# A change to a kernel

A Trainium2 kernel in Tile for eight cores. Each change is traced through the code before it is run; then its result is given, and at the end why.

## The inputs

From the reference program:

~~~python
D_MODEL = 1024
BATCH = 1
SEQ = 1024
DEPTH = 1
CHUNK = 64
D_MIX = D_MODEL
M_HEADS = 4
M_WIDTH = D_MIX // 2
M_HEAD_DIM = M_WIDTH // M_HEADS
CONV_K = 4
A_HEAD_DIM = 64
A_WIDTH = D_MIX - M_WIDTH
A_HEADS = A_WIDTH // A_HEAD_DIM
A_KV_HEADS = 2
A_GROUPS = A_HEADS // A_KV_HEADS
WINDOW = 128
W_CHUNKS = WINDOW // CHUNK
REL_BUCKETS = 32
REL_MAX_DIST = 128
N_GROUPS = 4
EXPERTS_PER_GROUP = 4
N_EXPERTS = N_GROUPS * EXPERTS_PER_GROUP
TOP_K_INNER = 2
D_EXPERT = 512
RMS_EPS = 1e-6
PROJ_SIZES = (M_WIDTH, M_WIDTH, M_WIDTH, M_WIDTH, M_HEADS, M_HEADS,
              A_WIDTH, A_KV_HEADS * A_HEAD_DIM, A_KV_HEADS * A_HEAD_DIM)
PROJ_WIDTH = sum(PROJ_SIZES)
F_GATE_OFFSET = 4 * M_WIDTH + M_HEADS
kernel_name = "hymba_mlstm_swa_sink_hier_moe"
_drawn_inputs = setup_float32
def setup_float32(seed: int = 0) -> dict:
    key = jax.random.key(0)
    ks = jax.random.split(key, 20)
    f32 = jnp.float32
    nrm = lambda k, shape, sc: jax.random.normal(k, shape, f32) * sc
    b_in = nrm(ks[2], (DEPTH, PROJ_WIDTH), 0.02)
    b_in = b_in.at[:, F_GATE_OFFSET:F_GATE_OFFSET + M_HEADS].add(jnp.linspace(3.0, 6.0, M_HEADS))
    return {
        "x": nrm(ks[0], (BATCH, SEQ, D_MODEL), 1.0),
        "norm_mix": 1.0 + nrm(ks[1], (DEPTH, D_MODEL), 0.02),
        "w_in": nrm(ks[3], (DEPTH, D_MODEL, PROJ_WIDTH), D_MODEL ** -0.5),
        "b_in": b_in,
        "conv_qk": nrm(ks[4], (DEPTH, CONV_K, 2 * M_WIDTH), CONV_K ** -0.5),
        "mlstm_norm": 1.0 + nrm(ks[5], (DEPTH, M_WIDTH), 0.02),
        "sinks": nrm(ks[6], (DEPTH, A_HEADS), 0.5),
        "rel_bias": nrm(ks[7], (REL_BUCKETS, A_HEADS), 0.5),
        "w_out": nrm(ks[8], (DEPTH, D_MIX, D_MODEL), D_MIX ** -0.5),
        "norm_ffn": 1.0 + nrm(ks[9], (DEPTH, D_MODEL), 0.02),
        "w_grp": nrm(ks[10], (DEPTH, D_MODEL, N_GROUPS), D_MODEL ** -0.5),
        "b_grp": nrm(ks[11], (DEPTH, N_GROUPS), 0.01),
        "w_er": nrm(ks[12], (DEPTH, D_MODEL, N_EXPERTS), D_MODEL ** -0.5),
        "b_er": nrm(ks[13], (DEPTH, N_EXPERTS), 0.01),
        "w_gate": nrm(ks[14], (DEPTH, N_EXPERTS, D_MODEL, D_EXPERT), D_MODEL ** -0.5),
        "w_up": nrm(ks[15], (DEPTH, N_EXPERTS, D_MODEL, D_EXPERT), D_MODEL ** -0.5),
        "w_down": nrm(ks[16], (DEPTH, N_EXPERTS, D_EXPERT, D_MODEL), D_EXPERT ** -0.5),
        "norm_final": 1.0 + nrm(ks[17], (D_MODEL,), 0.02),
    }
def setup_float32(seed=0):
    import zlib
    import numpy as np
    out = dict(_drawn_inputs(seed))
    spreads = {}
    factors = {'mlstm_norm': 3.302,
     'sinks': 8.0,
     'b_grp': 15.47,
     'b_er': 20.486,
     'norm_final': 8.258,
     'norm_ffn': 3.346}
    for name, (base, spread) in spreads.items():
        noise = np.random.default_rng([zlib.crc32(name.encode()), seed]).standard_normal(out[name].shape)
        drawn = base * np.exp(spread * noise) if base else spread * noise
        out[name] = __import__('jax').numpy.asarray(drawn.astype(out[name].dtype))
    for name, factor in factors.items():
        out[name] = (out[name] * factor).astype(out[name].dtype)
    return out
def setup_inputs():
    return {k: jnp.asarray(v).astype(jnp.bfloat16) for k, v in setup_float32(0).items()}
~~~

## The kernel

This version passes the check below. Parts that the changes do not touch are left out, as marked.

~~~python
import numpy as np
import ml_dtypes
import concourse.bass as bass
from concourse import mybir
from concourse.replica_groups import PhysicalAddress, get_dma_mask_from_physical, logical_to_physical_core_id
from concourse.kernels.custom_comms.mesh import tile_mesh_allgather_device, tile_mesh_alltoall_device
BF = mybir.dt.bfloat16
F32 = mybir.dt.float32
F16 = mybir.dt.float16
U32 = mybir.dt.uint32
AF = mybir.ActivationFunctionType
ALU = mybir.AluOpType
AX = mybir.AxisListType
G = [list(range(8))]
EIGHT = ("core_a", "core_b", "hbm")
NEG = -1.0e30
NW = 3
KAPPA = 0.25 * 128.0 ** -0.5
def input_shard_spec():
    return {
        "rel_bias": (None, ("core_a", "core_b")),
        "sinks": (None, ("core_a", "core_b")),
    }
def _buckets():
    def small(n):
        if n < 8:
            return n
        for lim, b in ((12, 8), (16, 9), (23, 10), (32, 11), (46, 12), (64, 13), (91, 14)):
            if n < lim:
                return b
        return 15
    return [small(abs(i - 191)) + (16 if i > 191 else 0) for i in range(320)]
def _consts():
    b = np.zeros((128, 352), np.float32)
    b[:, 0:128] = np.eye(128)
    b[:, 128:256] = (np.arange(128)[:, None] < np.arange(128)[None, :])
    b[:, 256:320] = np.arange(64)
    b[:, 320:336] = np.arange(16)
    b[:, 336:352] = np.arange(16) // 4
    oh = np.zeros((32, 320), np.float32)
    for i, k in enumerate(_buckets()):
        oh[k, i] = 1.0
    pt = np.zeros((8, 128, 2), np.float32)
    for p in range(8):
        pt[p, :, 0] = p % 2
        pt[p, :, 1] = 0.0 if p % 2 else NEG
    bf = ml_dtypes.bfloat16
    return b.astype(bf), oh.astype(bf), pt
def kernel(tc, ins, outs):
    nc = tc.nc
    V, S, T, PL, SY = nc.vector, nc.scalar, nc.tensor, nc.gpsimd, nc.sync
    cb_np, oh_np, pt_np = _consts()
    cb_d = nc.inline_tensor(cb_np, name="cb")
    oh_d = nc.inline_tensor(oh_np, name="oh")
    pt_d = nc.inline_tensor(pt_np, name="ptab")
    bias_d = nc.dram_tensor("bias_scr", [128, 2, 320], F32)
    pid = nc.partition_id()
    half = pid % 2
    head = pid // 2
    kvh = pid // 4
    x_d = ins["x"][0]
    with tc.sbuf_pool(name="sb", bufs=1) as sb, tc.psum_pool(name="ps", bufs=8) as pp, \
            tc.sbuf_pool(name="wk", bufs=2) as wk:
        from contextlib import ExitStack
        es_a = ExitStack()
        es_b = ExitStack()
        PERS = {"iou", "rbf", "onesq", "cbs", "rows", "cfs", "xown", "nffb", "nfin", "wo", "wg0", "wg1", "wu0", "wu1", "wd0", "wd1", "onesf",
                "onesb", "epst", "cols", "rb", "wr", "wrf", "mra", "mrm"}
        es_1 = ExitStack()
        P1 = {"xa0", "xa1", "xa2", "xa3", "xh", "wqk", "wtl", "dg", "Rb", "bbc", "ball"} | {f"xh{k}" for k in range(8)} | {f"xl{k}" for k in range(8)}
        cur = [es_a.enter_context(tc.sbuf_pool(name="pa", bufs=1))]
        pa1 = es_1.enter_context(tc.sbuf_pool(name="pa1", bufs=1))
        def mk(name, shape, dt=F32):
            return (sb if name in PERS else pa1 if name in P1 else cur[0]).tile(shape, dt, name=name, tag=name)
        def ps(shape=(128, 512), dt=F32):
            return pp.tile(list(shape), dt, name="psb", tag="psb")
        S.preload_act_table_set("natural_log_exp_and_others")
        cb = mk("cbs", [128, 352], BF)
        SY.dma_start(out=cb[:], in_=cb_d[:, :])
        identb, ut = cb[:, 0:128], cb[:, 128:256]
        xt_ = []
        for j in range(4):
            t = mk(f"xa{j}", [128, 1024], BF)
            SY.dma_start(out=t[:], in_=x_d[bass.ds(half * 512 + 128 * j, 128), :])
            xt_.append(t)
        xh = mk("xh", [128, 1024], BF)
        SY.dma_start(out=xh[:], in_=x_d[bass.ds(half * 384, 128), :])
        xs = [xh] + xt_
        rows = mk("rows", [32, 128], BF)
        SY.dma_start(out=rows[0:8, :], in_=ins["norm_mix"][0].rearrange("(a b) -> a b", b=128))
        SY.dma_start(out=rows[8:16, :], in_=ins["norm_ffn"][0].rearrange("(a b) -> a b", b=128))
        SY.dma_start(out=rows[16:20, :], in_=ins["mlstm_norm"][0].rearrange("(a b) -> a b", b=128))
        SY.dma_start(out=rows[20:22, :], in_=ins["b_in"][0, 0:1024].rearrange("(a b) -> a b", b=512)[:, bass.ds(head * 128, 128)])
        SY.dma_start(out=rows[22:26, :], in_=ins["conv_qk"][0, :, bass.ds(head * 128, 128)])
        SY.dma_start(out=rows[26:30, :], in_=ins["conv_qk"][0, :, bass.ds(head * 128 + 512, 128)])
        ball = mk("ball", [1, 2824], BF)
        SY.dma_start(out=ball[:], in_=ins["b_in"][:, :])
        oh = mk("ohs", [32, 320], BF)
        SY.dma_start(out=oh[:], in_=oh_d[:, :])
        relb = mk("relb", [32, 2], BF)
        SY.dma_start(out=relb[:], in_=ins["rel_bias"][:, :])
        w_d = ins["w_in"][0].rearrange("(k p) c -> p k c", p=128)
        wqk = mk("wqk", [128, 8, 256], BF)
        wtl = mk("wtl", [128, 8, 520], BF)
        SY.dma_start(out=wtl[:, :, 0:128], in_=w_d[:, :, bass.ds(head * 128 + 1024, 128)])
        SY.dma_start(out=wtl[:, :, 128:136], in_=w_d[:, :, 2048:2056])
        SY.dma_start(out=wqk[:, :, 128:256], in_=w_d[:, :, bass.ds(head * 128 + 512, 128)])
        SY.dma_start(out=wqk[:, :, 0:128], in_=w_d[:, :, bass.ds(head * 128, 128)])
        SY.dma_start(out=wtl[:, :, 136:264], in_=w_d[:, :, bass.ds(head * 128 + 2056, 128)])
        SY.dma_start(out=wtl[:, :, 264:328], in_=w_d[:, :, bass.ds(kvh * 64 + 2568, 64)])
        SY.dma_start(out=wtl[:, :, 328:392], in_=w_d[:, :, bass.ds(kvh * 64 + 2696, 64)])
        SY.dma_start(out=wtl[:, :, 392:520], in_=w_d[:, :, bass.ds(head * 128 + 1536, 128)])
        flag = mk("flag", [128, 2], F32)
        SY.dma_start(out=flag[:], in_=pt_d[bass.ds(pid, 1), :, :].rearrange("a p c -> (a p) c"))
        sink = mk("sink", [128, 2], BF)
        SY.dma_start(out=sink[:], in_=ins["sinks"][:, :].to_broadcast([128, 2]))
        xown = mk("xown", [128, 1024], BF)
        wr = mk("wr", [128, 8, 20], BF)
        rb = mk("rb", [128, 20], BF)
        nffb = mk("nffb", [128, 1024], BF)
        nfin = mk("nfin", [128, 1024], BF)
        es_m = ExitStack()
        es_m.enter_context(tc.manual_schedule(engines={mybir.EngineType.SP, mybir.EngineType.PE, mybir.EngineType.Activation, mybir.EngineType.DVE}))
        onesf = mk("onesf", [128, 128], F32)
        V.memset(onesf[:], 1.0)
        onesq = mk("onesq", [128, 128], BF)
        PL.memset(onesq[:], 1.0)
        onesb = mk("onesb", [1, 128], BF)
        V.memset(onesb[:], 1.0)
# ... lines 130 to 133 left out
        fum = mk("fum", [65, 512], F32)
        PL.memset(fum[:], 0.0)
        sel3 = mk("sel3", [65, 3], F32)
        PL.memset(sel3[:], 0.0)
        for n in range(3):
            PL.memset(sel3[32 * n:32 * n + 1, n:n + 1], 1.0)
        one5 = mk("one512", [1, 512], F32)
        PL.memset(one5[:], 1.0)
        cf = mk("cfs", [128, 224], F32)
        PL.tensor_copy(cf[:, 0:128], cb[:, 0:128])
        PL.tensor_copy(cf[:, 128:224], cb[:, 256:352])
        identf, iota64, iota16, grp16 = cf[:, 0:128], cf[:, 128:192], cf[:, 192:208], cf[:, 208:224]
        iou = mk("iou", [128, 32], U32)
        PL.tensor_copy(iou[:], cb[:, 320:352])
        wrf = mk("wrf", [128, 8, 24], F32)
        PL.memset(wrf[:], 0.0)
        rbf = mk("rbf", [128, 24], F32)
        PL.memset(rbf[:], -3.0e38)
        id16 = mk("id16", [128, 128], F16)
        PL.tensor_copy(id16[:], cb[:, 0:128])
        ss = mk("ss", [128, 5], F32)
        for t in (1, 2, 3, 4, 0):
            j = wk.tile([128, 1024], BF, name="junk")
            if t in (2, 4):
                V.scalar_tensor_tensor(j[:], xs[t][:], 1.0, xs[t][:], ALU.mult, ALU.mult, accum_out=ss[:, t:t + 1])
            else:
                S.activation(j[:], xs[t][:], AF.Square, accum_out=ss[:, t:t + 1])
        rstd = mk("rstd", [128, 5], F32)
        S.activation(rstd[:], ss[:], AF.Ln, bias=eps, scale=1.0 / 1024)
        S.activation(rstd[:], rstd[:], AF.Exp, scale=-0.5)
        cps = ps([128, 32], BF)
        T.transpose(cps[:, 0:30], rows[0:30, :], identb[0:30, 0:30])
        cols = mk("cols", [128, 32], F32)
        V.tensor_copy(cols[:, 0:30], cps[:, 0:30])
# ... lines 168 to 171 left out
        for o, n, src in bofs:
            V.tensor_copy(brow[:, o:o + n], ball[:, src:src + n] if isinstance(src, int) else ball[:, bass.ds(src, n)])
        xh_, xl_ = [], []
        tps = {}
        def xtrans(k):
            p = ps([128, 640], BF)
            for t in range(5):
                T.transpose(p[:, t * 128:(t + 1) * 128], xs[t][:, k * 128:(k + 1) * 128], identb)
            tps[k] = p
        wmp = ps()
        for _ in range(24):
            T.matmul(wmp[:, 0:128], identb, identb, start=True, stop=True)
        xtrans(0)
        xtrans(1)
        dg = mk("dg", [128, 5, 128], F32)
        V.tensor_tensor(dg[:], identf.rearrange("p (a c) -> p a c", a=1).to_broadcast([128, 5, 128]),
                        rstd[:].rearrange("p (a c) -> p a c", c=1).to_broadcast([128, 5, 128]), ALU.mult)
        Rb = mk("Rb", [128, 640], F32)
        pr = [ps(), ps()]
        T.matmul(pr[0][:, 0:384], onesf[:], dg[:, 0:3, :].rearrange("p a c -> p (a c)"), start=True, stop=True)
        T.matmul(pr[1][:, 0:256], onesf[:], dg[:, 3:5, :].rearrange("p a c -> p (a c)"), start=True, stop=True)
        S.copy(Rb[:, 0:384], pr[0][:, 0:384])
# ... lines 194 to 201 left out
        BW = SY.dma_start(out=bias_d[:, :, :], in_=bsk[:])
# ... lines 203 to 207 left out
        SY.dma_start(out=bias[:], in_=bass.AP(bias_d, 127, [[639, 128], [320, 2], [1, 192]]))
        SY.dma_start(out=xown[:], in_=x_d.rearrange("(a s) d -> s a d", s=8)[bass.ds(pid, 1), :, :].rearrange("s a d -> (s a) d"))
        SY.dma_start(out=rb[:, 0:4], in_=ins["b_grp"][:, :].to_broadcast([128, 4]))
        SY.dma_start(out=rb[:, 4:20], in_=ins["b_er"][:, :].to_broadcast([128, 16]))
        SY.dma_start(out=wr[:, :, 0:4], in_=ins["w_grp"][0].rearrange("(k p) c -> p k c", p=128))
        SY.dma_start(out=wr[:, :, 4:20], in_=ins["w_er"][0].rearrange("(k p) c -> p k c", p=128))
        SY.dma_start(out=nffb[:], in_=ins["norm_ffn"][:, :].to_broadcast([128, 1024]))
        wg, wu, wd = [], [], []
        def load_expert(e, after=None):
            for nm, lst, shp, src in (("wg", wg, [128, 8, 512], "w_gate"), ("wu", wu, [128, 8, 512], "w_up"), ("wd", wd, [128, 4, 1024], "w_down")):
                t = mk(f"{nm}{e}", shp, BF)
                d = SY.dma_start(out=t[:], in_=ins[src][0, bass.ds(pid * 2 + e, 1)].rearrange("a (k p) f -> p (a k) f", p=128))
                if after is not None:
                    tc.add_manual_dep(d.ins, after.ins.name, mybir.DependencyInfo(mybir.DependencyClass.Sync, mybir.DependencyReason.DATA), reason="late weights")
                lst.append(t)
            return d
# ... lines 224 to 234 left out
        pv = [ps([128, 2, 136]), ps([128, 2, 136])]
        def mm1(k):
            hl = (xh_[k], xl_[k])
            for t in range(4):
                for i in range(2):
                    if k == 0 and i == 0 and t % 2 == 0:
                        T.matmul(pv[t // 2][:], onesb[:], brow[:, 0:136].rearrange("p (a c) -> p a c", a=1).to_broadcast([1, 2, 136]), start=True, stop=False)
                    T.matmul(pv[t // 2][:, t % 2, :], hl[i][:, 128 + t * 128:256 + t * 128], wtl[:, k, 0:136], start=False, stop=(k == 7 and i == 1 and t % 2 == 1))
            for c in (1, 0):
                w = wqk[:, k, c * 128:(c + 1) * 128]
                for i in range(2):
                    T.matmul(pqk[c][:], w, hl[i][:, 128:640], start=(k == 0 and i == 0), stop=(k == 7 and i == 1))
        tmps = {}
        def lo_part(k):
            (PL if k % 2 else V).tensor_sub(xl_[k][:], tmps[k][:], xh_[k][:])
        for k in range(8):
            tmps[k] = wk.tile([128, 640], F32, name="xtmp", bufs=3)
# ... lines 252 to 287 left out
        V.tensor_scalar(pre[0][:, 0:3], pre[0][:, 0:3], flag[:, 0:1], None, ALU.mult)
        def cw(c, j):
            return cols[:, 22 + 4 * c + j:23 + 4 * c + j]
        def conv(c):
            for j in range(1, 4):
                V.scalar_tensor_tensor(cvs[c][:], pre[c][:, j:j + 512], cw(c, j), cvs[c][:], ALU.mult, ALU.add)
# ... lines 294 to 299 left out
        za = [mk(f"za{t}", [128, 2, 256], F16) for t in range(3)]
        def zt(t):
            return za[2][:, 0, :] if t == 0 else za[(t - 1) // 2][:, (t - 1) % 2, :]
        def att_proj(ts):
            p = ps([128, 2, 256])
            c0 = 264 if ts[0] == 0 else 136
            n = len(ts)
            T.matmul(p[:, 0:n, 0:392 - c0], onesb[:], brow[:, c0:392].rearrange("p (a c) -> p a c", a=1).to_broadcast([1, n, 392 - c0]), start=True, stop=False)
            for m, t in enumerate(ts):
                for k in range(8):
                    T.matmul(p[:, m, 0:392 - c0], xh_[k][:, t * 128:(t + 1) * 128], wtl[:, k, c0:392], start=False, stop=(k == 7 and m == n - 1))
            return p
# ... lines 312 to 337 left out
        for t in range(4):
            T.transpose(pk[:, t * 128:(t + 1) * 128], kT[:, t * 128:(t + 1) * 128], identf)
        def conv_step(c, j):
            V.scalar_tensor_tensor(cvs[c][:], pre[c][:, j:j + 512], cw(c, j), cvs[c][:], ALU.mult, ALU.add)
        conv_step(0, 1)
# ... lines 343 to 352 left out
        pq = pp.tile([64, 2, 512], F16, name="psq", tag="psb")
# ... lines 354 to 358 left out
        pkk = pp.tile([64, 640], F16, name="pskk", tag="psb")
# ... lines 360 to 364 left out
        T.matmul(po_[:], onesb[:], brow[:, 392:520].rearrange("p (a c) -> p a c", a=1).to_broadcast([1, 4, 128]), start=True, stop=False)
        def o_proj(t):
            sl = slice(128 + t * 128, 256 + t * 128)
            for k in range(8):
                for i in range(2):
                    T.matmul(po_[:, t, :], (xh_[k], xl_[k])[i][:, sl], wtl[:, k, 392:520], start=False, stop=(k == 7 and i == 1 and t == 3))
# ... lines 371 to 378 left out
        PT = mk("PTa", [128, 8, 256], F16)
        psc = {}
        def score_mm(i):
            psc[i] = ps([128, 2, 192])
            for h in range(2):
                T.matmul(psc[i][:, h, :], aqT[:, h, i * 128:(i + 1) * 128], akT[:, 64 + 128 * i:256 + 128 * i], start=True, stop=True)
        def score_add(i):
            V.scalar_tensor_tensor(sc[:, 2 * i:2 * i + 2, :], psc[i][:], 0.125, (bias0 if i == 0 else bias)[:], ALU.mult, ALU.add)
        def row_max(b):
            r = slice(4 * b, 4 * b + 4)
            mxb = mx[:, 2 * b:2 * b + 2, :].rearrange("p a b -> p (a b)")
            V.tensor_reduce(mxb, sc[:, r, :], AX.X, ALU.max)
            V.tensor_max(mxb, mxb, sinkf[:, 2 * b:2 * b + 2, :].rearrange("p a b -> p (a b)"))
            V.tensor_scalar(nmx[:, r], mxb, -1.0, None, ALU.mult)
            V.tensor_add(es[:, r], sinkf[:, 2 * b:2 * b + 2, :].rearrange("p a b -> p (a b)"), nmx[:, r])
        def soft_exp(b):
            for g in range(4 * b, 4 * b + 4):
                S.activation(Pm[:, g, 64:256], sc[:, g, :], AF.Exp, bias=nmx[:, g:g + 1], accum_out=sm[:, g:g + 1])
# ... lines 397 to 423 left out
        D = []
# ... lines 425 to 431 left out
        to = cvs[1][:].rearrange("p (a c) -> p a c", a=4)
# ... lines 433 to 436 left out
        es_1.close()
        cur[0] = es_a.enter_context(tc.sbuf_pool(name="pa2", bufs=1, reuse_waits="tile"))
        PL.tensor_tensor(wrf[:, :, 0:4], wr[:, :, 0:4], nf_c.rearrange("p (a c) -> p a c", c=1).to_broadcast([128, 8, 4]), ALU.mult)
        PL.tensor_tensor(wrf[:, :, 8:24], wr[:, :, 4:20], nf_c.rearrange("p (a c) -> p a c", c=1).to_broadcast([128, 8, 16]), ALU.mult)
        PL.tensor_copy(rbf[:, 0:4], rb[:, 0:4])
        PL.tensor_copy(rbf[:, 8:24], rb[:, 4:20])
        def w_mm(b):
            w = 512 - 128 * b
            p = ps()
            T.matmul(p[:, 0:w], kT[:, b * 128:(b + 1) * 128], qT[:, b * 128:512], start=True, stop=True)
            t = mk(f"W{b}", [128, w], F32)
            V.tensor_mul(t[:], p[:, 0:w], D[b][:])
            Wt.append(t)
        def pt_mm(i):
            p = pp.tile([128, 2, 256], F16, name="pspt", tag="psb")
            for h in range(2):
                for u in range(2):
                    T.transpose(p[:, h, u * 128:(u + 1) * 128], Pm[:, 2 * i + h, u * 128:(u + 1) * 128], id16[:])
            (S.copy if i % 2 else V.tensor_copy)(PT[:, 2 * i:2 * i + 2, :], p[:])
# ... lines 456 to 462 left out
        pn = [ps(), ps()]
        def intra(j):
            o = pn[j // 2][:, (j % 2) * 129:(j % 2) * 129 + 129]
            for b in range(j + 1):
                T.matmul(o, Wt[b][:, (j - b) * 128:(j - b + 1) * 128], vaug[:, b, :], start=(b == 0), stop=(b == j))
# ... lines 468 to 506 left out
        for j in range(4):
            jk = wk.tile([128, 128], F32, name="jk")
# ... lines 509 to 523 left out
        load_expert(1, mixw)
        SY.dma_start(out=nfin[:], in_=ins["norm_final"].rearrange("(a d) -> a d", a=1).to_broadcast([128, 1024]))
        mrm = mk("mrm", [64, 8, 128], F32)
        tile_mesh_alltoall_device(tc, mrm[:], mixm[:], "R (q S) i f -> S (i q) R f", replica_groups=G, stream="mixm")
        es_a.close()
        cur[0] = es_b.enter_context(tc.sbuf_pool(name="pb", bufs=1, reuse_waits="tile"))
        wk2 = es_b.enter_context(tc.sbuf_pool(name="wk2", bufs=2, reuse_waits="tile"))
        po2 = [ps(), ps()]
        for hf in range(2):
            T.matmul(po2[hf][:], identb, xown[:, hf * 512:(hf + 1) * 512], start=True, stop=False)
        for part, mr in ((1, mra), (0, mrm)):
            mTh = mk(f"mTh{part}", [128, 4, 128], BF)
            mTl = mk(f"mTl{part}", [128, 4, 128], BF)
            p = ps([128, 4, 128])
            for h in range(4):
                for hf in range(2):
                    T.transpose(p[:, h, hf * 64:(hf + 1) * 64], mr[:, 2 * h + hf, :], identf[0:64, 0:64])
            if part == 0:
                tm = mk("tm", [128, 4, 128], F32)
                V.tensor_tensor(tm[:], p[:], ml_c.rearrange("p (a o) -> p a o", o=1).to_broadcast([128, 4, 128]), ALU.mult)
                S.copy(mTh[:], tm[:])
                V.tensor_sub(mTl[:], tm[:], mTh[:])
            else:
                S.copy(mTh[:], p[:])
                V.tensor_sub(mTl[:], p[:], mTh[:])
            for i, mt in enumerate((mTh, mTl)):
                for k in range(4):
                    for hf in range(2):
                        T.matmul(po2[hf][:], mt[:, k, :], wo[:, 4 * part + k, hf * 512:(hf + 1) * 512], start=False, stop=(part == 0 and k == 3 and i == 1))
        x1 = mk("x1", [128, 1024], F32)
        V.tensor_copy(x1[:, 0:512], po2[0][:])
        S.copy(x1[:, 512:1024], po2[1][:])
        hw = mk("hw", [128, 1024], F32)
        PL.tensor_mul(hw[:, 0:512], x1[:, 0:512], nffb[:, 0:512])
        PL.tensor_mul(hw[:, 512:1024], x1[:, 512:1024], nffb[:, 512:1024])
        xnT = mk("xnT", [128, 8, 128], F32)
        for hb in range(2):
            p = ps([128, 4, 128])
            for k in range(4):
                T.transpose(p[:, k, :], x1[:, (4 * hb + k) * 128:(4 * hb + k + 1) * 128], identf)
            (S.copy if hb else V.tensor_copy)(xnT[:, 4 * hb:4 * hb + 4, :], p[:])
        s2 = mk("s2", [128, 4], F32)
        j = wk2.tile([128, 1024], F32, name="junkf", bufs=1)
        S.activation(j[:], x1[:], AF.Square, accum_out=s2[:, 0:1])
        S.activation(s2[:, 1:2], s2[:, 0:1], AF.Ln, bias=eps, scale=1.0 / 1024)
        S.activation(s2[:, 1:2], s2[:, 1:2], AF.Exp, scale=-0.5)
# ... lines 570 to 573 left out
        lg = mk("lg", [128, 24], F32)
        V.scalar_tensor_tensor(lg[:], p[:, 0:24], r2, rbf[:], ALU.mult, ALU.add)
        hn2 = mk("hn2", [128, 1024], BF)
        S.activation(hn2[:], hw[:], AF.Copy, scale=r2)
# ... lines 578 to 582 left out
        V.tensor_tensor(sel[:], iou[:, 16:32], gidx[:, 0:1].to_broadcast([128, 16]), ALU.not_equal)
        V.scalar_tensor_tensor(sel[:], sel[:], -3.0e38, lg[:, 8:24], ALU.mult, ALU.add)
        e8 = mk("e8", [128, 8], F32)
        eidx = mk("eidx", [128, 8], U32)
        V.max(e8[:], sel[:])
        V.max_index(eidx[:], e8[:], sel[:])
        A = mk("A", [128, 2, 16], F32)
# ... lines 590 to 593 left out
        p = ps()
        T.matmul(p[:, 0:16], ut, Ab[:], start=True, stop=True)
        rk = mk("rk", [128, 16], F32)
        V.scalar_tensor_tensor(rk[:], p[:, 0:16], 1.0, Ab[:], ALU.add, ALU.mult)
        NS = 16 * NW
        rke = rk[:].rearrange("p (s e o) -> p e s o", e=2, o=1)
        Pk = [mk(f"Pk{e}", [128, 8, NS], BF) for e in range(2)]
        for e in range(2):
            V.tensor_tensor(Pk[e][:], rke[:, e].to_broadcast([128, 8, NS]),
                            iota64[:, 1:NS + 1].rearrange("p (o c) -> p o c", o=1).to_broadcast([128, 8, NS]), ALU.is_equal)
        pg = mk("pg", [128, 4], F32)
        V.tensor_scalar(pg[:, 3:4], g8[:, 0:1], -1.0, None, ALU.mult)
        ge = mk("ge", [128, 4], F32)
        S.activation(ge[:], lg[:, 0:4], AF.Exp, bias=pg[:, 3:4], accum_out=pg[:, 0:1])
        w2 = mk("w2", [128, 4], F32)
        V.tensor_sub(w2[:, 0:1], e8[:, 1:2], e8[:, 0:1])
        S.activation(w2[:, 1:2], w2[:, 0:1], AF.Exp)
        pn = ps()
        T.matmul(pn[:, 0:16], onesq[:], Ab[:], start=True, stop=True)
        cnt = mk("cnt", [16, 16], F32)
        S.copy(cnt[:], pn[0:16, 0:16])
        cntr = mk("cntr", [16, 8, 2], F32)
        tile_mesh_alltoall_device(tc, cntr[:], cnt[:].rearrange("p (s e) -> p s e", e=2), replica_groups=G, stream="cnt")
        rcv = []
        for e in range(2):
            snd = mk(f"snd{e}", [128, 8, 8, NS], BF)
            for k in range(8):
                p = ps([128, 8, NS])
                T.matmul(p[:], hn2[:, k * 128:(k + 1) * 128], Pk[e][:], start=True, stop=True)
                (S.copy if k % 2 else V.tensor_copy)(snd[:, :, k, :], p[:])
            r = mk(f"rcv{e}", [128, 8, 8, NS], BF)
            tile_mesh_alltoall_device(tc, r[:].rearrange("p r k c -> p r (k c)"), snd[:].rearrange("p r k c -> p r (k c)"), replica_groups=G, stream=f"x{e}")
            rcv.append(r)
        Pg = mk("Pg", [128, 2, NW, 8, 16], BF)
        V.tensor_scalar(w2[:, 2:3], w2[:, 1:2], 1.0, None, ALU.add)
        V.tensor_mul(w2[:, 2:3], w2[:, 2:3], pg[:, 0:1])
        V.reciprocal(w2[:, 2:3], w2[:, 2:3])
        V.tensor_mul(w2[:, 3:4], w2[:, 2:3], w2[:, 1:2])
        gw = mk("gw", [128, 16], F32)
        V.tensor_scalar(gw[:], A[:, 0, :], w2[:, 2:3], None, ALU.mult)
        V.scalar_tensor_tensor(gw[:], A[:, 1, :], w2[:, 3:4], gw[:], ALU.mult, ALU.add)
        gwe = gw[:].rearrange("p (s e o) -> p e s o", e=2, o=1)
        for e in range(2):
            for w in range(NW):
                V.tensor_tensor(Pg[:, e, w], Pk[e][:, :, w * 16:(w + 1) * 16], gwe[:, e].to_broadcast([128, 8, 16]), ALU.mult)
        PTm = mk("PTm", [128, 2 * NW, 128], BF)
        for g in range(2 * NW):
            p = ps([128, 128], BF)
            T.transpose(p[:], Pg[:, g // NW, g % NW].rearrange("p s c -> p (s c)"), identb)
            (S.copy if g % 2 else V.tensor_copy)(PTm[:, g, :], p[:])
        cmx = mk("cmx", [16, 2], F32)
        V.tensor_reduce(cmx[:], cntr[:].rearrange("p r e -> p e r"), AX.X, ALU.max)
        cmi = mk("cmi", [16, 4], U32)
        V.tensor_copy(cmi[:, 0:2], cmx[:])
        V.tensor_reduce(cmx[0:1, 0:1], cnt[0:1, :], AX.X, ALU.max)
        V.tensor_copy(cmi[0:1, 2:3], cmx[0:1, 0:1])
        ENG3 = (mybir.EngineType.PE, mybir.EngineType.Activation, mybir.EngineType.DVE)
        need = [nc.values_load(cmi[0:1, e:e + 1], engines=ENG3, min_val=0, max_val=128) for e in range(2)]
        ysb = [mk(f"ysb{e}", [128, NW, 1024], BF) for e in range(2)]
        yrc = [mk(f"yrc{e}", [128, NW, 1024], BF) for e in range(2)]
        for e in range(2):
            PL.memset(ysb[e][:, 2:NW, :], 0.0)
        def ffn(e, w0, nw):
            n = nw * 128
            hT = wk2.tile([128, 4, nw, 8, 16], BF, name=f"hT{nw}")
            for f in range(4):
                pgt, pup = ps([128, 8, nw * 16]), ps([128, 8, nw * 16])
                for pt, wt in ((pgt, wg[e]), (pup, wu[e])):
                    for k in range(8):
                        T.matmul(pt[:], wt[:, k, f * 128:(f + 1) * 128], rcv[e][:, :, k, w0 * 16:(w0 + nw) * 16], start=(k == 0), stop=(k == 7))
                sg = wk2.tile([128, 8, nw * 16], F32, name=f"sg{nw}")
                S.activation(sg[:], pgt[:], AF.Silu)
                V.tensor_mul(hT[:, f].rearrange("p w r c -> p r w c"), sg[:].rearrange("p r (w c) -> p r w c", c=16),
                             pup[:].rearrange("p r (w c) -> p r w c", c=16))
            pd = [[ps() for hf in range(2)] for w in range(nw)]
            for f in range(4):
                for w in range(nw):
                    for hf in range(2):
                        T.matmul(pd[w][hf][:], hT[:, f, w].rearrange("p r c -> p (r c)"), wd[e][:, f, hf * 512:(hf + 1) * 512], start=(f == 0), stop=(f == 3))
            for w in range(nw):
                for hf in range(2):
                    (S.copy if hf else V.tensor_copy)(ysb[e][:, w0 + w, hf * 512:(hf + 1) * 512], pd[w][hf][:])
        po3 = [ps(), ps()]
        def combine(e):
            for w in range(NW):
                for hf in range(2):
                    T.matmul(po3[hf][:], PTm[:, e * NW + w, :], yrc[e][:, w, hf * 512:(hf + 1) * 512], start=(e == 0 and w == 0), stop=(e == 1 and w == NW - 1))
        for e in range(2):
            ffn(e, 0, 2)
            for w in range(2, NW):
                with tc.If(need[e] > 16 * w):
                    ffn(e, w, 1)
            tile_mesh_alltoall_device(tc, yrc[e][:], ysb[e][:], "R (S c) g f -> S (R c) g f", replica_groups=G, stream=f"y{e}")
        H = (slice(0, 512), slice(512, 1024))
        over = nc.values_load(cmi[0:1, 2:3], engines=ENG3 + (mybir.EngineType.SP,), min_val=0, max_val=128)
        with tc.If(over > NS):
            gov = mk("gov", [128, 16], F32)
            V.tensor_scalar(gov[:], rk[:], float(NS) + 0.5, None, ALU.is_ge)
            V.tensor_mul(gov[:], gov[:], gw[:])
            hn2T = cur[0].tile([128, 8, 128], BF, name="hn2T", tag="snd1")
            for k in range(8):
                p = ps([128, 128], BF)
                T.transpose(p[:], hn2[:, k * 128:(k + 1) * 128], identb)
                V.tensor_copy(hn2T[:, k, :], p[:])
            cni = mk("cni", [1, 16], U32)
            V.tensor_copy(cni[:], cnt[0:1, :])
            for ex in range(16):
              mine = nc.values_load(cni[0:1, ex:ex + 1], engines=ENG3 + (mybir.EngineType.SP,), min_val=0, max_val=128)
              with tc.If(mine > NS):
                SY.dma_start(out=wg[0][:], in_=ins["w_gate"][0, ex].rearrange("(k p) f -> p k f", p=128))
                SY.dma_start(out=wu[0][:], in_=ins["w_up"][0, ex].rearrange("(k p) f -> p k f", p=128))
                SY.dma_start(out=wd[0][:], in_=ins["w_down"][0, ex].rearrange("(k p) f -> p k f", p=128))
                hO = wk2.tile([128, 4, 128], BF, name="hO")
                for f in range(4):
                    pgt, pup = ps(), ps()
                    for pt, wt in ((pgt, wg[0]), (pup, wu[0])):
                        for k in range(8):
                            T.matmul(pt[:, 0:128], wt[:, k, f * 128:(f + 1) * 128], hn2T[:, k, :], start=(k == 0), stop=(k == 7))
                    sg = wk2.tile([128, 8, 16], F32, name="sg1")
                    sgf = sg[:].rearrange("p r c -> p (r c)")
                    S.activation(sgf, pgt[:, 0:128], AF.Silu)
                    V.tensor_mul(hO[:, f, :], sgf, pup[:, 0:128])
                for hf in range(2):
                    p = ps()
                    for f in range(4):
                        T.matmul(p[:], hO[:, f, :], wd[0][:, f, H[hf]], start=(f == 0), stop=(f == 3))
                    V.scalar_tensor_tensor(x1[:, H[hf]], p[:], gov[:, ex:ex + 1], x1[:, H[hf]], ALU.mult, ALU.add)
        S.preload_act_table_set("natural_log_exp_and_others")
        combine(0)
        combine(1)
        x2 = mk("x2", [128, 1024], F32)
        for hf in range(2):
            V.tensor_add(x2[:, H[hf]], po3[hf][:], x1[:, H[hf]])
        s3 = mk("s3", [128, 4], F32)
        xf = cur[0].tile([128, 1024], F32, name="xf", tag="snd0")
        for hf in range(2):
            j = wk2.tile([128, 512], F32, name="jf", bufs=1)
            S.activation(j[:], x2[:, H[hf]], AF.Square, accum_out=s3[:, hf:hf + 1])
            V.tensor_mul(xf[:, H[hf]], x2[:, H[hf]], nfin[:, H[hf]])
        V.tensor_add(s3[:, 2:3], s3[:, 0:1], s3[:, 1:2])
        S.activation(s3[:, 3:4], s3[:, 2:3], AF.Ln, bias=eps, scale=1.0 / 1024)
        S.activation(s3[:, 3:4], s3[:, 3:4], AF.Exp, scale=-0.5)
        ob = mk("ob", [128, 1024], BF)
        S.activation(ob[:, H[0]], xf[:, H[0]], AF.Copy, scale=s3[:, 3:4])
        V.tensor_scalar(ob[:, H[1]], xf[:, H[1]], s3[:, 3:4], None, ALU.mult)
        oa = [cur[0].tile([128, n, 1024], BF, name=f"oall{g}", tag=f"oall{g}") for g, n in enumerate((3, 4))]
        with tc.collective(replica_groups=G, shared_outs=[oa[0][:], oa[1][:]], sems=2, stream="out") as cc:
            for arm in tc.SwitchCoreId([mybir.EngineType.Pool], n=256):
                me = int(arm.logical)
                base = me - me % 8
                root = logical_to_physical_core_id(base, arm.node_id_4)
                dst = PhysicalAddress.from_phys(root, node_id=arm.node_id_4)
                def mask(r):
                    return get_dma_mask_from_physical(logical_to_physical_core_id(base + r, arm.node_id_4), root)
                r = me - base
                if r:
                    g = 0 if r < 4 else 1
                    cc.remote_dma(oa[g][:, r - 1 - 3 * g, :], ob[:], remote_sem=cc.sems[g], pid=dst.pnc, routing_id=dst.rid, dma_engine_mask=mask(r))
                else:
                    cc.wait_entry_barrier(synchronizes=[])
                    for g, rr in enumerate((range(1, 4), range(4, 8))):
                        cc.wait_inc(cc.sems[g], sum(bin(mask(r)).count("1") for r in rr), acquire=[oa[g][:]])
        with tc.If(pid == 0):
            out_v = outs[0][0].rearrange("(a r) d -> a r d", r=8)
            SY.dma_start(out=out_v[:, 0:1, :], in_=ob[:].rearrange("p (a d) -> p a d", a=1))
            SY.dma_start(out=out_v[:, 1:4, :], in_=oa[0][:])
            SY.dma_start(out=out_v[:, 4:8, :], in_=oa[1][:])
        es_m.close()
        es_b.close()
~~~

## The check

Each version is built for the chip and then run in the instruction-level simulator with its race detector on. The run must end, and the outputs must be finite and agree with the reference within bounds. A version can fail by a data race, a semaphore race, a deadlock, NaN or inf, wrong values, a read of memory that it has not written, or a refusal by the build. The simulator fills memory that was never written with NaN and refuses most reads of bytes that still belong to an earlier tile. Tile gives a tile its slot at its first write; tiles of one tag take their slots in the order in which the code first writes them, while other ready work may be reordered; a deadlock over slots is found when the kernel is built.

## Change 1, to the kernel above

~~~diff
--- before.py
+++ after.py
@@ -636,11 +636,6 @@
         for e in range(2):
             for w in range(NW):
                 V.tensor_tensor(Pg[:, e, w], Pk[e][:, :, w * 16:(w + 1) * 16], gwe[:, e].to_broadcast([128, 8, 16]), ALU.mult)
-        PTm = mk("PTm", [128, 2 * NW, 128], BF)
-        for g in range(2 * NW):
-            p = ps([128, 128], BF)
-            T.transpose(p[:], Pg[:, g // NW, g % NW].rearrange("p s c -> p (s c)"), identb)
-            (S.copy if g % 2 else V.tensor_copy)(PTm[:, g, :], p[:])
         cmx = mk("cmx", [16, 2], F32)
         V.tensor_reduce(cmx[:], cntr[:].rearrange("p r e -> p e r"), AX.X, ALU.max)
         cmi = mk("cmi", [16, 4], U32)
@@ -648,11 +643,14 @@
         V.tensor_reduce(cmx[0:1, 0:1], cnt[0:1, :], AX.X, ALU.max)
         V.tensor_copy(cmi[0:1, 2:3], cmx[0:1, 0:1])
         ENG3 = (mybir.EngineType.PE, mybir.EngineType.Activation, mybir.EngineType.DVE)
-        need = [nc.values_load(cmi[0:1, e:e + 1], engines=ENG3, min_val=0, max_val=128) for e in range(2)]
-        ysb = [mk(f"ysb{e}", [128, NW, 1024], BF) for e in range(2)]
-        yrc = [mk(f"yrc{e}", [128, NW, 1024], BF) for e in range(2)]
-        for e in range(2):
-            PL.memset(ysb[e][:, 2:NW, :], 0.0)
+        H = (slice(0, 512), slice(512, 1024))
+        YN = ((NW,), (2, NW - 2))
+        ysb = [[mk(f"ysb{e}{a}", [128, n, 1024], BF) for a, n in enumerate(YN[e])] for e in range(2)]
+        yrc = [[mk(f"yrc{e}{a}", [128, n, 1024], BF) for a, n in enumerate(YN[e])] for e in range(2)]
+        PL.memset(ysb[0][0][:, 2:NW, :], 0.0)
+        PL.memset(ysb[1][1][:], 0.0)
+        def yslot(y, e, w):
+            return y[0][0][:, w, :] if e == 0 else y[1][w // 2][:, w % 2, :]
         def ffn(e, w0, nw):
             n = nw * 128
             hT = wk2.tile([128, 4, nw, 8, 16], BF, name=f"hT{nw}")
@@ -672,20 +670,35 @@
                         T.matmul(pd[w][hf][:], hT[:, f, w].rearrange("p r c -> p (r c)"), wd[e][:, f, hf * 512:(hf + 1) * 512], start=(f == 0), stop=(f == 3))
             for w in range(nw):
                 for hf in range(2):
-                    (S.copy if hf else V.tensor_copy)(ysb[e][:, w0 + w, hf * 512:(hf + 1) * 512], pd[w][hf][:])
+                    (S.copy if hf else V.tensor_copy)(yslot(ysb, e, w0 + w)[:, hf * 512:(hf + 1) * 512], pd[w][hf][:])
         po3 = [ps(), ps()]
-        def combine(e):
-            for w in range(NW):
+        def combine(e, w0, w1):
+            for w in range(w0, w1):
                 for hf in range(2):
-                    T.matmul(po3[hf][:], PTm[:, e * NW + w, :], yrc[e][:, w, hf * 512:(hf + 1) * 512], start=(e == 0 and w == 0), stop=(e == 1 and w == NW - 1))
-        for e in range(2):
-            ffn(e, 0, 2)
-            for w in range(2, NW):
-                with tc.If(need[e] > 16 * w):
-                    ffn(e, w, 1)
-            tile_mesh_alltoall_device(tc, yrc[e][:], ysb[e][:], "R (S c) g f -> S (R c) g f", replica_groups=G, stream=f"y{e}")
-        H = (slice(0, 512), slice(512, 1024))
-        over = nc.values_load(cmi[0:1, 2:3], engines=ENG3 + (mybir.EngineType.SP,), min_val=0, max_val=128)
+                    T.matmul(po3[hf][:], PTm[:, e * NW + w, :], yslot(yrc, e, w)[:, H[hf]], start=False, stop=(e == 1 and w == NW - 1))
+        def back(e, a):
+            tile_mesh_alltoall_device(tc, yrc[e][a][:], ysb[e][a][:], "R (S c) g f -> S (R c) g f", replica_groups=G, stream=f"y{e}{a}")
+        for hf in range(2):
+            T.matmul(po3[hf][:], identf, x1[:, H[hf]], start=True, stop=False)
+        ffn(0, 0, 2)
+        PTm = mk("PTm", [128, 2 * NW, 128], BF)
+        for g in range(2 * NW):
+            p = ps([128, 128], BF)
+            T.transpose(p[:], Pg[:, g // NW, g % NW].rearrange("p s c -> p (s c)"), identb)
+            (S.copy if g % 2 else V.tensor_copy)(PTm[:, g, :], p[:])
+        need = [nc.values_load(cmi[0:1, e:e + 1], engines=ENG3, min_val=0, max_val=128) for e in range(1)]
+        with tc.If(need[0] > 32):
+            ffn(0, 2, 1)
+        back(0, 0)
+        ffn(1, 0, 2)
+        back(1, 0)
+        need.append(nc.values_load(cmi[0:1, 1:2], engines=ENG3, min_val=0, max_val=128))
+        with tc.If(need[1] > 32):
+            ffn(1, 2, 1)
+        back(1, 1)
+        combine(0, 0, NW)
+        ENG5 = ENG3 + (mybir.EngineType.SP, mybir.EngineType.Pool)
+        over = nc.values_load(cmi[0:1, 2:3], engines=ENG5, min_val=0, max_val=128)
         with tc.If(over > NS):
             gov = mk("gov", [128, 16], F32)
             V.tensor_scalar(gov[:], rk[:], float(NS) + 0.5, None, ALU.is_ge)
@@ -697,47 +710,45 @@
                 V.tensor_copy(hn2T[:, k, :], p[:])
             cni = mk("cni", [1, 16], U32)
             V.tensor_copy(cni[:], cnt[0:1, :])
-            for ex in range(16):
-              mine = nc.values_load(cni[0:1, ex:ex + 1], engines=ENG3 + (mybir.EngineType.SP,), min_val=0, max_val=128)
-              with tc.If(mine > NS):
-                SY.dma_start(out=wg[0][:], in_=ins["w_gate"][0, ex].rearrange("(k p) f -> p k f", p=128))
-                SY.dma_start(out=wu[0][:], in_=ins["w_up"][0, ex].rearrange("(k p) f -> p k f", p=128))
-                SY.dma_start(out=wd[0][:], in_=ins["w_down"][0, ex].rearrange("(k p) f -> p k f", p=128))
-                hO = wk2.tile([128, 4, 128], BF, name="hO")
-                for f in range(4):
-                    pgt, pup = ps(), ps()
-                    for pt, wt in ((pgt, wg[0]), (pup, wu[0])):
-                        for k in range(8):
-                            T.matmul(pt[:, 0:128], wt[:, k, f * 128:(f + 1) * 128], hn2T[:, k, :], start=(k == 0), stop=(k == 7))
-                    sg = wk2.tile([128, 8, 16], F32, name="sg1")
-                    sgf = sg[:].rearrange("p r c -> p (r c)")
-                    S.activation(sgf, pgt[:, 0:128], AF.Silu)
-                    V.tensor_mul(hO[:, f, :], sgf, pup[:, 0:128])
-                for hf in range(2):
-                    p = ps()
+            with tc.For_i(0, 16) as ex:
+                mine = nc.values_load(cni[0:1, bass.ds(ex, 1)], engines=ENG5, min_val=0, max_val=128)
+                with tc.If(mine > NS):
+                    SY.dma_start(out=wg[0][:], in_=ins["w_gate"][0, bass.ds(ex, 1)].rearrange("a (k p) f -> p (a k) f", p=128))
+                    SY.dma_start(out=wu[0][:], in_=ins["w_up"][0, bass.ds(ex, 1)].rearrange("a (k p) f -> p (a k) f", p=128))
+                    SY.dma_start(out=wd[0][:], in_=ins["w_down"][0, bass.ds(ex, 1)].rearrange("a (k p) f -> p (a k) f", p=128))
+                    hO = wk2.tile([128, 4, 128], BF, name="hO")
                     for f in range(4):
-                        T.matmul(p[:], hO[:, f, :], wd[0][:, f, H[hf]], start=(f == 0), stop=(f == 3))
-                    V.scalar_tensor_tensor(x1[:, H[hf]], p[:], gov[:, ex:ex + 1], x1[:, H[hf]], ALU.mult, ALU.add)
+                        pgt, pup = ps(), ps()
+                        for pt, wt in ((pgt, wg[0]), (pup, wu[0])):
+                            for k in range(8):
+                                T.matmul(pt[:, 0:128], wt[:, k, f * 128:(f + 1) * 128], hn2T[:, k, :], start=(k == 0), stop=(k == 7))
+                        sg = wk2.tile([128, 8, 16], F32, name="sg1")
+                        sgf = sg[:].rearrange("p r c -> p (r c)")
+                        S.activation(sgf, pgt[:, 0:128], AF.Silu)
+                        V.tensor_mul(hO[:, f, :], sgf, pup[:, 0:128])
+                    yo = wk2.tile([128, 1024], F32, name="yo", bufs=1)
+                    for hf in range(2):
+                        p = ps()
+                        for f in range(4):
+                            T.matmul(p[:], hO[:, f, :], wd[0][:, f, H[hf]], start=(f == 0), stop=(f == 3))
+                        V.tensor_scalar(yo[:, H[hf]], p[:], gov[:, bass.ds(ex, 1)], None, ALU.mult)
+                        T.matmul(po3[hf][:], identf, yo[:, H[hf]], start=False, stop=False)
         S.preload_act_table_set("natural_log_exp_and_others")
-        combine(0)
-        combine(1)
-        x2 = mk("x2", [128, 1024], F32)
-        for hf in range(2):
-            V.tensor_add(x2[:, H[hf]], po3[hf][:], x1[:, H[hf]])
+        combine(1, 0, NW)
         s3 = mk("s3", [128, 4], F32)
         xf = cur[0].tile([128, 1024], F32, name="xf", tag="snd0")
         for hf in range(2):
             j = wk2.tile([128, 512], F32, name="jf", bufs=1)
-            S.activation(j[:], x2[:, H[hf]], AF.Square, accum_out=s3[:, hf:hf + 1])
-            V.tensor_mul(xf[:, H[hf]], x2[:, H[hf]], nfin[:, H[hf]])
+            S.activation(j[:], po3[hf][:], AF.Square, accum_out=s3[:, hf:hf + 1])
+            V.tensor_mul(xf[:, H[hf]], po3[hf][:], nfin[:, H[hf]])
         V.tensor_add(s3[:, 2:3], s3[:, 0:1], s3[:, 1:2])
         S.activation(s3[:, 3:4], s3[:, 2:3], AF.Ln, bias=eps, scale=1.0 / 1024)
         S.activation(s3[:, 3:4], s3[:, 3:4], AF.Exp, scale=-0.5)
         ob = mk("ob", [128, 1024], BF)
         S.activation(ob[:, H[0]], xf[:, H[0]], AF.Copy, scale=s3[:, 3:4])
         V.tensor_scalar(ob[:, H[1]], xf[:, H[1]], s3[:, 3:4], None, ALU.mult)
-        oa = [cur[0].tile([128, n, 1024], BF, name=f"oall{g}", tag=f"oall{g}") for g, n in enumerate((3, 4))]
-        with tc.collective(replica_groups=G, shared_outs=[oa[0][:], oa[1][:]], sems=2, stream="out") as cc:
+        oa = cur[0].tile([128, 7, 1024], BF, name="oall", tag="oall")
+        with tc.collective(replica_groups=G, shared_outs=[oa[:, g, :] for g in range(7)], sems=7, stream="out") as cc:
             for arm in tc.SwitchCoreId([mybir.EngineType.Pool], n=256):
                 me = int(arm.logical)
                 base = me - me % 8
@@ -747,16 +758,15 @@
                     return get_dma_mask_from_physical(logical_to_physical_core_id(base + r, arm.node_id_4), root)
                 r = me - base
                 if r:
-                    g = 0 if r < 4 else 1
-                    cc.remote_dma(oa[g][:, r - 1 - 3 * g, :], ob[:], remote_sem=cc.sems[g], pid=dst.pnc, routing_id=dst.rid, dma_engine_mask=mask(r))
+                    cc.remote_dma(oa[:, r - 1, :], ob[:], remote_sem=cc.sems[r - 1], pid=dst.pnc, routing_id=dst.rid, dma_engine_mask=mask(r))
                 else:
                     cc.wait_entry_barrier(synchronizes=[])
-                    for g, rr in enumerate((range(1, 4), range(4, 8))):
-                        cc.wait_inc(cc.sems[g], sum(bin(mask(r)).count("1") for r in rr), acquire=[oa[g][:]])
+                    for g in range(7):
+                        cc.wait_inc(cc.sems[g], bin(mask(g + 1)).count("1"), acquire=[oa[:, g, :]])
         with tc.If(pid == 0):
             out_v = outs[0][0].rearrange("(a r) d -> a r d", r=8)
-            SY.dma_start(out=out_v[:, 0:1, :], in_=ob[:].rearrange("p (a d) -> p a d", a=1))
-            SY.dma_start(out=out_v[:, 1:4, :], in_=oa[0][:])
-            SY.dma_start(out=out_v[:, 4:8, :], in_=oa[1][:])
+            SY.dma_start(out=out_v[:, 0, :], in_=ob[:])
+            for g in (0, 3, 1, 4, 2, 5, 6):
+                (SY if g < 3 else S).dma_start(out=out_v[:, g + 1, :], in_=oa[:, g, :])
         es_m.close()
         es_b.close()
~~~

### Trace

1. Hunks, in order.
 - PTm's six transposes leave their place before `cmx`.
 - `need` loads move. `ysb`/`yrc` become nested lists by `YN = ((NW,), (2, NW - 2))`: [128,3,1024] for expert 0, [128,2,1024] and [128,1,1024] for expert 1. The memsets follow, and `yslot` is new.
 - `ffn` writes through `yslot`. `po3` (2 banks, tag psb) is now seeded by `identf` × `x1` and stays open to the end. PTm is built after `ffn(0, 0, 2)`. Three return collectives y00, y10, y11 replace two. `combine(0, ...)` comes before the overflow block.
 - The overflow block becomes a `For_i(0, 16)` on five engines, adds through `yo` into `po3`, and leaves `x1` alone.
 - `x2` is gone: `po3` feeds the square and the `nfin` product.
 - The gather uses one `oa` [128,7,1024], seven semaphores and per-slice output DMAs on SY and S.

2. `yslot`. Expert 0: w = 0, 1, 2 gives `ysb[0][0][:, w, :]`. Expert 1: w=0 gives `[1][0][:,0]`, w=1 gives `[1][0][:,1]`, w=2 gives `[1][1][:,0]`. Each result is [128,1024], and both `[:, hf*512:...]` and `[:, H[hf]]` cut 512 columns from it. All indices are in range.

3. Is any y byte sent before it is written? `ffn(0,0,2)` writes slots 0 and 1 of expert 0, and `PL.memset(ysb[0][0][:, 2:NW, :], 0.0)` covers slot 2 if the `If` is not taken. `ffn(1,0,2)` fills both slots of `ysb[1][0]` before `back(1, 0)`. `PL.memset(ysb[1][1][:], 0.0)` fills the whole third tile. The memset targets SBUF, which Pool may write. The conditional `ffn(e,2,1)` overwrites it later, and Tile tracks that WAW. Every byte has a writer.

4. `need`. `need[0]` is loaded from `cmi[0:1,0:1]`, `need[1]` from `cmi[0:1,1:2]`, `over` from `[0:1,2:3]`. The reduce that reuses `cmx[0:1,0:1]` comes after `V.tensor_copy(cmi[:, 0:2], cmx[:])` on DVE, and `cmi` column 0 is not rewritten. The old test `need[e] > 16 * w` ran only for w=2, hence > 32, as now.

5. PTm. It is first written after `ffn(0,0,2)`; its first reader is `combine(0, 0, NW)`, later in PE order. `Pg` is complete earlier on DVE. Indices `e * NW + w` run 0..5 of 6.

6. Do the PSUM slots run out, with `po3` held from its seed? Eight slots, two for `po3`, six left. In `ffn(e,0,2)` pgt/pup rotate in pairs, each freed by Silu and `V.tensor_mul`. Then four `pd` tiles are first written: 4 + the last pair = 6. So at most 8 are live, and the last pair drains through ACT and DVE without needing `pd`. PTm's transposes take one slot each and drain by copies. `ffn(e,2,1)` needs two `pd` plus pairs. The overflow body needs pairs, then single `p` tiles. No cycle of slots appears.

7. Accumulation flags. The seed has `start=True, stop=False` in each `po3` bank (512 fp32 = exactly one bank). Everything after has `start=False`; the single `stop` is at e=1, w=2. Could another `start=True` clear its bits? The Trainium skill's PSUM page says `first_mm` clears only the bank it writes, and `po3` owns its two banks while live, so the other groups fall in other banks. The sum is x1 + six combine terms + overflow terms, what `x2` used to be. `identf` is fp32 and so is `x1`, a legal pair, and PSUM adds in fp32. `x1`'s two halves were copied from `po2` well before.

8. Final reads. `S.activation(j[:], po3[hf][:], ...)` and `V.tensor_mul(xf[...], po3[hf][:], nfin[...])` touch the same bank from two engines, which the skill's PSUM page calls a collision if simultaneous. Tile's bank tracker serializes two engines on one bank within a tensor, so reads are ordered. The multiply has one PSUM input; `nfin` is in SBUF. Both readers wait for the last `combine(1, ...)` matmul. That suspicion is answered.

9. Overflow loop. On trip 0, `mine` is read from `cni[0:1, 0]`; trip 7 reads column 7; trip 15 reads 15, the last of 16. Weight slice `bass.ds(ex, 1)` keeps a unit axis that "a (k p) f -> p (a k) f" folds away, giving [128,8,512] and [128,4,1024], as the tiles want. `yo` is written by DVE halves from PSUM times a [128,1] scalar, then read by PE in fp32. The next taken trip waits for those matmuls. `sg1` rotates inside the body.

10. Does the loop lack an engine? The back edge barriers all engines; `ENG5` names PE, ACT, DVE, SP and Pool, for both `over` and `mine`, so all five take the same branch. Inside an untaken `mine` every engine skips alike, and no collective sits inside the loop, so cores may diverge here without a missing partner. `For_i` is called with two bounds and no step; the default is not printed, and nothing shown makes it an error.

11. Cross-core waits. `combine(0, ...)` makes PE wait for y00. Each peer sends y00 after its own `ffn(0,...)`, which needs only x0 data already exchanged. y10 and y11 need only expert-1 data. No core's send depends on a receiver's later step. Stream names y00, y10, y11 are distinct.

12. Space. `x2` (4096 B) leaves, `yo` (4096 B, one buffer) enters; y tiles and `oa` keep their totals: 2+1 = 3 slots, 3+4 = 7 slots. `xf` needs 4096 B in tag snd0, whose tile has 8·8·48·2 = 6144 B. There is no growth.

13. Gather. r=1 writes `oa[:,0,:]` and increments sems[0]; r=4 slice 3, sems[3]; r=7 slice 6, sems[6]. The root waits `bin(mask(g + 1)).count("1")` on sems[g], for g=0 mask(1), for g=6 mask(7): each semaphore has exactly one sender and its own full count. The former grouped waits summed those same counts. Each wait acquires its slice.

14. Output. Row slot 0 takes `ob`; g = 0,1,2 go on SY, 3..6 on S, to out slots g+1, all seven covered once. Each reads its acquired slice and the destinations are disjoint. The ACT queue may issue HWDGE. `pid` is an all-engine value already used in DVE offsets through `head`, and Tile gives S its branch too.

15. Weighing. No fault survives. The riskiest new access is `po3` held open across three collectives, the `If`s and a loop; it closes by the 2 + 4 + 2 = 8 slot count and the single `start=True` per bank. The builder's handling of `For_i` inside an `If` is the leftover risk. The forecast is a pass.

Verdict before the run: it passes the check (chance of passing: 75 in 100).

### Result

The version deadlocked.

~~~text
concourse.bass_interp.DeadlockException: Deadlock detected!
Tile psb_1348 (needed by I-1346, BassTileConditionalBlock from kernel.py::690) is waiting for a slot of tag 'psb' (without tag= or offset=, a tile's tag is its name) of pool 'ps' (bufs=8); only 2 of that tag's slots are held (by psb_1202, psb_1203), but this control-flow block can't start until as many are free as its body uses.
If the tiles on a line above must be live at the same time, raise bufs= for their tag or give some of them another tag.
Core 0, ins I-1449, InstRemoteDMABroadcastHostgenTriggerAnt from custom_comms/mesh.py::144 deadlocked waiting for instruction I-1442, InstTensorCopy from kernel.py::673 to complete in instruction I-1449
Core 0, ins I-1449, InstRemoteDMABroadcastHostgenTriggerAnt from custom_comms/mesh.py::144 deadlocked waiting for instruction I-1443, InstTensorCopy from kernel.py::673 to complete in instruction I-1449
Core 0, ins I-1450, InstRemoteWaitInc from custom_comms/mesh.py::156 deadlocked waiting for instruction I-1449, InstRemoteDMABroadcastHostgenTriggerAnt from custom_comms/mesh.py::144 to complete in instruction I-1450
Core 0, ins I-1454, InstMatmult from kernel.py::661 deadlocked waiting for instruction I-1435, InstMatmult from kernel.py::670 to start in instruction I-1454
Core 0, ins I-1454, InstMatmult from kernel.py::661 deadlocked waiting for instruction I-1346, BassTileConditionalBlock from kernel.py::690 to start in instruction I-1454
Core 0, ins I-1455, InstMatmult from kernel.py::661 deadlocked waiting for instruction I-1435, InstMatmult from kernel.py::670 to start in instruction I-1455
Core 0, ins I-1455, InstMatmult from kernel.py::661 deadlocked waiting for instruction I-1454, InstMatmult from kernel.py::661 to start in instruction I-1455
Core 0, ins I-1456, InstMatmult from kernel.py::661 deadlocked waiting for instruction I-1455, InstMatmult from kernel.py::661 to start in instruction I-1456
Core 0, ins I-1457, InstMatmult from kernels/tile
~~~

## Trying a fix

The conditional block at line 690, `tc.If(need[0] > 32)`, cannot start: `psb_1202` and `psb_1203` hold two of eight slots, and the body needs more than the other six. The message is cut after that chain. The held pair is `po3`, now written by its seed before the block; formerly its first write followed both `If`s. `ffn(0, 2, 1)` writes 4·2 + 2 = 10 psb tiles, so rotation can use all eight slots. A block reserves its slots at entry, whatever the live peak. The same slip stands in `ffn(1, 2, 1)`; the overflow block has eight transposes, then ten tiles. A repair must keep each body within six. Packing finished groups into shared banks gives 4 and 1 + 4 = 5, and keeps the early seed.

~~~diff
--- before.py
+++ after.py
@@ -655,13 +655,15 @@
             n = nw * 128
             hT = wk2.tile([128, 4, nw, 8, 16], BF, name=f"hT{nw}")
+            m = 4 if nw == 1 else 1
             for f in range(4):
-                pgt, pup = ps([128, 8, nw * 16]), ps([128, 8, nw * 16])
+                if f % m == 0:
+                    pgt, pup = ps([128, m, 8, nw * 16]), ps([128, m, 8, nw * 16])
                 for pt, wt in ((pgt, wg[e]), (pup, wu[e])):
                     for k in range(8):
-                        T.matmul(pt[:], wt[:, k, f * 128:(f + 1) * 128], rcv[e][:, :, k, w0 * 16:(w0 + nw) * 16], start=(k == 0), stop=(k == 7))
+                        T.matmul(pt[:, f % m], wt[:, k, f * 128:(f + 1) * 128], rcv[e][:, :, k, w0 * 16:(w0 + nw) * 16], start=(k == 0), stop=(k == 7))
                 sg = wk2.tile([128, 8, nw * 16], F32, name=f"sg{nw}")
-                S.activation(sg[:], pgt[:], AF.Silu)
+                S.activation(sg[:], pgt[:, f % m], AF.Silu)
                 V.tensor_mul(hT[:, f].rearrange("p w r c -> p r w c"), sg[:].rearrange("p r (w c) -> p r w c", c=16),
-                             pup[:].rearrange("p r (w c) -> p r w c", c=16))
+                             pup[:, f % m].rearrange("p r (w c) -> p r w c", c=16))
             pd = [[ps() for hf in range(2)] for w in range(nw)]
             for f in range(4):
@@ -705,8 +707,8 @@
             V.tensor_mul(gov[:], gov[:], gw[:])
             hn2T = cur[0].tile([128, 8, 128], BF, name="hn2T", tag="snd1")
+            p = ps([128, 8, 128], BF)
             for k in range(8):
-                p = ps([128, 128], BF)
-                T.transpose(p[:], hn2[:, k * 128:(k + 1) * 128], identb)
-                V.tensor_copy(hn2T[:, k, :], p[:])
+                T.transpose(p[:, k, :], hn2[:, k * 128:(k + 1) * 128], identb)
+            V.tensor_copy(hn2T[:], p[:])
             cni = mk("cni", [1, 16], U32)
             V.tensor_copy(cni[:], cnt[0:1, :])
@@ -718,13 +720,13 @@
                     SY.dma_start(out=wd[0][:], in_=ins["w_down"][0, bass.ds(ex, 1)].rearrange("a (k p) f -> p (a k) f", p=128))
                     hO = wk2.tile([128, 4, 128], BF, name="hO")
+                    pgt, pup = ps(), ps()
                     for f in range(4):
-                        pgt, pup = ps(), ps()
                         for pt, wt in ((pgt, wg[0]), (pup, wu[0])):
                             for k in range(8):
-                                T.matmul(pt[:, 0:128], wt[:, k, f * 128:(f + 1) * 128], hn2T[:, k, :], start=(k == 0), stop=(k == 7))
+                                T.matmul(pt[:, f * 128:(f + 1) * 128], wt[:, k, f * 128:(f + 1) * 128], hn2T[:, k, :], start=(k == 0), stop=(k == 7))
                         sg = wk2.tile([128, 8, 16], F32, name="sg1")
                         sgf = sg[:].rearrange("p r c -> p (r c)")
-                        S.activation(sgf, pgt[:, 0:128], AF.Silu)
-                        V.tensor_mul(hO[:, f, :], sgf, pup[:, 0:128])
+                        S.activation(sgf, pgt[:, f * 128:(f + 1) * 128], AF.Silu)
+                        V.tensor_mul(hO[:, f, :], sgf, pup[:, f * 128:(f + 1) * 128])
                     yo = wk2.tile([128, 1024], F32, name="yo", bufs=1)
                     for hf in range(2):
~~~

With `po3` holding two slots, the blocks need at most 4, 4 and 5 of the remaining six. Each packed tile is exactly 2 KiB. A later group's `start=True` clears bits only after the earlier group in that bank has ended, so its data stays. `po3` is in separate banks. The new same-bank reads and writes rely on Tile's ordering. The hidden risk is the nested `For_i` and how its slots are reserved; the arithmetic favours a pass. Chance of passing: 72 in 100.

The patched version passed the check.

The run confirms that the build gets past the block and the outputs hold; the patched version was not run on a chip. The patch cures the fault for the check. It gives up overlap inside the bodies: matmuls of group `f + 1` wait for reads of group `f` in the same bank. "A repair must keep each body within six" is too strong: that holds only for `ffn(0, 2, 1)` and `ffn(1, 2, 1)`, whose bodies do not use `po3`, and only while `po3` shares the tag and is held across the blocks. The overflow hunks are not proven alone.

## Why change 1 failed

The rule that decides the case, a body that does not use `po3`: a control-flow block starts only when as many slots of a tag are free as its body uses, by the wording of the message. That the ten requests of `ffn(0, 2, 1)` are capped at 8 is inferred, since the message prints no figure for the demand.

Before the change nothing held a slot across a block: `po3 = [ps(), ps()]` takes its slots at its first write, and that stood in `combine(0)`, behind the `If`s and the overflow block.

On a chip. The build stops while the instructions are being ordered, so no program exists and nothing reaches a chip.

The trace in hindsight. Step 6 went wrong. It saw that `po3` is held from its seed, then counted live tiles as if an `If` body were interleaved code: "`ffn(e,2,1)` needs two `pd` plus pairs", and then "No cycle of slots appears." Tiles that drain inside the body were taken to hand their slots on, so six would suffice.

The block is scheduled as one unit and waits for its slots before it starts. Setting the body's requests, capped at `bufs=8`, against the six that `po3` leaves would have shown the shortfall. The same count was applied to the overflow body ("needs pairs, then single `p` tiles"), and step 15 repeated the error with "2 + 4 + 2 = 8".

Step 13 is also loose: "The root waits" on `sems[g]`. By default `wait_inc` holds no engine; it makes this core's later reads and writes of the buffers in `acquire=` wait. The conclusion there stands.

To carry over. When a change leaves a tile live across an `If` or loop whose body does not use it, for instance by moving its first write ahead of the block, subtract its slots from the tag's `bufs` and compare with all the slots the block's body uses (one per request, at most `bufs`, is the safe count), not with its peak of live tiles.
